# A change to a kernel

A Trainium2 kernel in Tile for eight cores. Each change is traced through the code before it is run; then its result is given, and at the end why.

## The inputs

From the reference program:

~~~python
D_MODEL = 1024
BATCH = 1
SEQ = 1024
DEPTH = 2
HEAD_DIM = 64
N_HEADS_GDN = D_MODEL // 2 // HEAD_DIM
N_HEADS_RWKV = D_MODEL // 2 // HEAD_DIM
W_GDN = N_HEADS_GDN * HEAD_DIM
W_RWKV = N_HEADS_RWKV * HEAD_DIM
CONV_WIDTH = 4
GDN_CHUNK = 64
RWKV_DECAY_LORA = 64
RWKV_ICLR_LORA = 64
RWKV_GATE_LORA = 128
RWKV_GN_EPS = 64e-5
RWKV_IN = 3 * W_RWKV + RWKV_DECAY_LORA + RWKV_ICLR_LORA + RWKV_GATE_LORA
AB_IN = 4 * W_GDN + 2 * N_HEADS_GDN + RWKV_IN
AB_SPLITS = [3 * W_GDN, 4 * W_GDN, 4 * W_GDN + N_HEADS_GDN, 4 * W_GDN + 2 * N_HEADS_GDN]
RWKV_SPLITS = [W_RWKV, 2 * W_RWKV, 3 * W_RWKV, 3 * W_RWKV + RWKV_DECAY_LORA,
               3 * W_RWKV + RWKV_DECAY_LORA + RWKV_ICLR_LORA]
N_HEADS_RET = 8
RET_KEY_DIM = D_MODEL // N_HEADS_RET
RET_VAL_DIM = 2 * RET_KEY_DIM
W_RET_V = N_HEADS_RET * RET_VAL_DIM
RET_IN = 2 * D_MODEL + 2 * W_RET_V
RET_SPLITS = [D_MODEL, 2 * D_MODEL, 2 * D_MODEL + W_RET_V]
RET_CHUNK = 128
RET_GN_EPS = 1e-6
D_FF = 4 * D_MODEL
~~~

The reference program's inputs, by name, type and shape, before any split over the cores:

~~~text
x: bfloat16 [1, 1024, 1024]
norm_mix_pre: bfloat16 [2, 1024]
norm_mix_post: bfloat16 [2, 1024]
norm_mlp_pre: bfloat16 [2, 1024]
norm_mlp_post: bfloat16 [2, 1024]
mlp_w_up: bfloat16 [2, 1024, 4096]
mlp_w_down: bfloat16 [2, 4096, 1024]
ab_w_in: bfloat16 [1, 1024, 3856]
gdn_conv_w: bfloat16 [1, 4, 1536]
gdn_a_log: bfloat16 [1, 8]
gdn_dt_bias: bfloat16 [1, 8]
gdn_norm_w: bfloat16 [1, 64]
rwkv_mu: bfloat16 [1, 1792]
rwkv_w0: bfloat16 [1, 512]
rwkv_w2: bfloat16 [1, 64, 512]
rwkv_a0: bfloat16 [1, 512]
rwkv_a2: bfloat16 [1, 64, 512]
rwkv_g2: bfloat16 [1, 128, 512]
rwkv_k_k: bfloat16 [1, 512]
rwkv_k_a: bfloat16 [1, 512]
rwkv_r_k: bfloat16 [1, 8, 64]
rwkv_ln_w: bfloat16 [1, 512]
rwkv_ln_b: bfloat16 [1, 512]
ab_w_out: bfloat16 [1, 1024, 1024]
ret_w_in: bfloat16 [1, 1024, 6144]
ret_gn_w: bfloat16 [1, 2048]
ret_w_out: bfloat16 [1, 2048, 1024]
~~~

## The kernel

This version passes the check below. Parts that the changes do not touch are left out, as marked.

~~~python
import numpy as np
import ml_dtypes
from concourse import mybir
import concourse.bass as bass
from concourse.kernels.custom_comms import mesh
F32 = mybir.dt.float32
BF = mybir.dt.bfloat16
A = mybir.AluOpType
AF = mybir.ActivationFunctionType
AX = mybir.AxisListType
GROUPS = [list(range(8))]
EM5 = float(np.exp(-0.5))
# ... lines 13 to 25 left out
def _consts():
# ... lines 27 to 30 left out
    ident = np.eye(128)
# ... lines 32 to 50 left out
        perm[2 * j + 1, 2 * j] = -1.0
        perm[2 * j, 2 * j + 1] = 1.0
    bits["perm"] = perm
    bits["caus"] = (i[:, None] <= i[None, :])
    off, o, arrs = {}, 0, []
    for k, v in bits.items():
        v = np.asarray(v, np.float32)
        off[k] = (o, o + v.shape[1])
        o += v.shape[1]
        arrs.append(v)
    cb = np.concatenate(arrs, 1).astype(ml_dtypes.bfloat16)
    sel = np.zeros((8, 8 * 128))
    for n in range(8):
        sel[n, n * 128:(n + 1) * 128] = 1.0
# ... lines 65 to 75 stand in the diff
    th = (np.arange(1024, dtype=np.float32)[None, :] * ang[:, None]).astype(np.float64)
    cs = np.repeat(np.cos(th), 2, 0)
    sn = np.repeat(np.sin(th), 2, 0)
    rope = np.concatenate([cs, sn], 1)
    lg = np.log1p(-np.exp2(-5.0 - np.arange(8)))
# ... lines 81 to 87 stand in the diff
    V, S, G, PE = nc.vector, nc.scalar, nc.gpsimd, nc.tensor
    cn, off = _consts()
    cd = {k: nc.inline_tensor(v, name="cst_" + k) for k, v in cn.items()}
    rope_d, gam_d = cd["rope"], cd["gam"]
    pid = nc.sync.partition_id()
    out_d = outs[0]
    strict, last = [False], {}
    def hold(fn):
        def call(*args, **kw):
            i = fn(*args, **kw)
            if strict[0]:
                e = i.ins.engine
                if e in last:
                    order(i, last[e])
                last[e] = i
            return i
        return call
    TT, TS, STT, CP, RED, CPR = [hold(f) for f in (V.tensor_tensor, V.tensor_scalar, V.scalar_tensor_tensor, V.tensor_copy, V.tensor_reduce, V.copy_predicated)]
    MM, TR = hold(PE.matmul), hold(PE.transpose)
    SC, SACT, STAB = hold(S.copy), hold(S.activation), hold(S.preload_act_table_set)
    GT, GTS, GCP = hold(G.tensor_tensor), hold(G.tensor_scalar), hold(G.tensor_copy)
    DMA = nc.sync.dma_start
    def after(dma, inst):
        tc.add_manual_dep(dma.ins, inst.ins.name, mybir.DependencyInfo(mybir.DependencyClass.Sync, mybir.DependencyReason.DATA), reason="keep the queue free")
    NOSYNC = mybir.DependencyInfo(mybir.DependencyClass.NoSync, mybir.DependencyReason.DATA)
    def order(a, b):
        tc.add_manual_dep(a.ins, b.ins.name, NOSYNC, reason="issue order")
    tab_now, tab_users = [], []
    def ACT(out, in_, func, **kw):
        i = SACT(out, in_, func, **kw)
        if func in (AF.Ln, AF.Exp, AF.Silu, AF.Tanh):
            if tab_now:
                tc.add_manual_dep(i.ins, tab_now[-1].ins.name, NOSYNC, reason="table set")
            tab_users.append(i)
        return i
    def table(name):
        p = STAB(name)
        for u in tab_users:
            tc.add_manual_dep(p.ins, u.ins.name, NOSYNC, reason="table set")
        tab_users.clear()
        tab_now.append(p)
    LNEXP, SILU = "natural_log_exp_and_others", "silu_and_others"
    from contextlib import ExitStack
    with ExitStack() as es:
        CP_ = es.enter_context(tc.sbuf_pool(name="cst", bufs=1))
        RG = es.enter_context(tc.sbuf_pool(name="ring", bufs=6))
        psx = ExitStack()
        psp = [psx.enter_context(tc.psum_pool(name="ps0", bufs=2))]
        def ps32(tag="pa"):
            return psp[0].tile([128, 512], F32, tag=tag, name="L%d_" % __import__("sys")._getframe(1).f_lineno)
        def ps16(tag="pa"):
            return psp[0].tile([128, 1024], BF, tag=tag, name="L%d_" % __import__("sys")._getframe(1).f_lineno)
        cb = CP_.tile([128, cn["cb"].shape[1]], BF, name="cb")
        identt = CP_.tile([128, 128], BF, name="identt")
        ident = identt[:]
        def C(k):
            return cb[:, off[k][0]:off[k][1]]
        mh = CP_.tile([128, 16], F32, name="mh")
        G.memset(mh[:], -0.5)
        eps6 = CP_.tile([128, 1], F32, name="eps6")
# ... lines 148 to 157 left out
        def ring(src, gate=None):
# ... lines 159 to 174 left out
        def rstd(P, ss, np_=128, n=1, scale=1.0 / 1024, eps=None, name="rst"):
# ... lines 176 to 185 left out
        def fl(t):
            return t.rearrange("p a b -> p (a b)")
# ... lines 188 to 192 left out
        def post(P, f, wpost, scl):
            ss = P.tile([128, 2], F32, name="jss")
            tmp = P.tile([128, 1024], F32, name="jtmp")
            for i in range(2):
                sq = P.tile([128, 512], BF, name="jsq", tag="jsc", bufs=2)
# ... lines 198 to 210 left out
        def junction(P, f, wpost, hin, scl, wpre):
# ... lines 212 to 230 left out
            sq = P.tile([128, 1024], BF, name="jsq2")
# ... lines 232 to 261 left out
            return f
        with tc.sbuf_pool(name="m0", bufs=1) as P:
            esG = ExitStack()
            PG = esG.enter_context(tc.sbuf_pool(name="m0g", bufs=1))
            PB = esG.enter_context(tc.sbuf_pool(name="m0b", bufs=1))
            esA = ExitStack()
            PA = esA.enter_context(tc.sbuf_pool(name="m0a", bufs=1))
            PEr = esA.enter_context(tc.sbuf_pool(name="m0e", bufs=1))
            rA = RG.tile([128, 2, 8, 4, 128], BF, tag="ring", name="rgA")
            rB = RG.tile([128, 8192], BF, tag="ring", name="rgB")
            rC = RG.tile([128, 8192], BF, tag="ring", name="rgC")
            uTh0 = [rA[:, i] for i in range(2)]
            cols = {}
            def carve(t, n):
# ... lines 276 to 285 stand in the diff
            g2 = carve(rC, 512)
            wr = ins["ab_w_in"][0].rearrange("(k p) c -> p k c", p=128)
            xf = ins["x"][0]
            nc.scalar.dma_start(out=ident, in_=cd["id"][:, :])
            nrow = carve(rC, 128)[0:32]
            nc.scalar.dma_start(out=nrow[0:16], in_=ins["norm_mix_pre"].rearrange("l (k p) -> (l k) p", p=128))
            nc.scalar.dma_start(out=nrow[16:32], in_=ins["norm_mlp_pre"].rearrange("l (k p) -> (l k) p", p=128))
            mu = PA.tile([128, 4], BF, name="mu")
            mud = ins["rwkv_mu"].rearrange("o c -> c o")
            with nc.allow_non_contiguous_dma("small columns"):
                nc.scalar.dma_start(out=mu[:, 2:4], in_=ins["rwkv_mu"][0, 1536:1792].rearrange("(a p) -> p a", p=128))
            x8 = carve(rC, 1024)[0:8]
            oh = PA.tile([8, 1], BF, name="oh")
            DMA(out=xown[:], in_=xf[bass.ds(pid * 128, 128), :])
            DMA(out=x8, in_=xf.rearrange("(n t) d -> n t d", t=128)[:, 127, :])
            with nc.allow_non_contiguous_dma("one column"):
                DMA(out=oh[:], in_=cd["prev"][bass.ds(pid, 1), :, :].rearrange("o a b -> (o a) b"))
# ... lines 303 to 314 stand in the diff
            rows = P.tile([128, 6, 64], BF, name="rows")
            colc = P.tile([128, 5], F32, name="colc")
            sel = P.tile([128, 8 * 128], BF, name="sel")
            G.memset(sel[:], 0.0)
            late_loads = []
            def wload(T, j, o):
                return DMA(out=win[T][:, :, j * 64:(j + 1) * 64], in_=wr[:, :, bass.ds(pid * 64 + o, 64)])
            DMA(out=winl, in_=wr[:, :, 3600:3856])
            DMA(out=w2p[0:64, 0, :], in_=ins["rwkv_w2"][0])
            DMA(out=w2p[64:128, 1, :], in_=ins["rwkv_a2"][0])
# ... lines 325 to 356 stand in the diff
            for nm in ("norm_mix_post", "norm_mlp_post"):
                wn[nm, 0] = bcrow(CP_, ins[nm][0], 1024, "%s%d" % (nm, 0), nc.sync)
            def rb(i, n=8):
                return rows[:, i, :].unsqueeze(1).to_broadcast([128, n, 64])
            def cb3(ap, n=8):
                return ap.unsqueeze(2).to_broadcast([128, n, 64])
            wcol = CP_.tile([128, 4, 8], BF, name="wcol")
            p = ps16("pb")
            PE.transpose(p[:, 0:32], nrow, ident[0:32, 0:32])
            CP(wcol[:].rearrange("p a b -> p (a b)"), p[:, 0:32])
            def norm_rows(x, np_, nm):
                sqd = PA.tile([128, 1024], BF, name="sqd")
                ss = PA.tile([128, 2], F32, name="xss", bufs=2)
                ACT(sqd[0:np_, 0:512], x[:, 0:512], AF.Square, accum_out=ss[0:np_, 0:1])
                STT(out=sqd[0:np_, 512:1024], in0=x[:, 512:1024], scalar=1.0, in1=x[:, 512:1024], op0=A.mult, op1=A.mult, accum_out=ss[0:np_, 1:2])
# ... lines 372 to 379 left out
            def proj_mm(T, pp, kh_, h):
                m = MT_[T]
                for k in range(4 * kh_, 4 * kh_ + 4):
                    i = MM(pp[h][0:m, :], lhsT=win[T][:, k, :], rhs=uTh0[k // 4][:, 4 * h:4 * h + 4, k % 4, :], start=(k == 0), stop=(k == 7))
                return i
            def proj_cp(T, pp):
                m = MT_[T]
                for h in range(2):
                    (CP if h == 0 else SC)(pc[T][0:m, 3 + 512 * h:515 + 512 * h], pp[h][0:m, :])
# ... lines 389 to 397 left out
            exchange([(uTh0[i].rearrange("p r k t -> p r (k t)"), uo[:, 4 * i:4 * i + 4].rearrange("p k t -> p (k t)")) for i in range(2)], repeat="R p f -> S p R f")
            u8 = norm_rows(x8, 8, 8)
            table(SILU)
            strict[0] = True
            uown = PA.tile([128, 8, 129], BF, name="uown", tag="xu", bufs=2)
            p = ps32("pb")
            for k in range(8):
                MM(p[:, k:k + 1], lhsT=u8[0:8, k * 128:(k + 1) * 128], rhs=oh[:], start=True, stop=True)
            uin = CP(uown[:, :, 1:129], uo[:])
            TT(out=uown[:, :, 0:1], in0=p[:, 0:8].unsqueeze(2), in1=wcol[:, 0, :].unsqueeze(2), op=A.mult)
            for d in late_loads:
                after(d, uin)
            p = ps32("pb")
            for j in range(2):
                for k in range(8):
# ... lines 413 to 420 stand in the diff
                STT(out=xs[:, j], in0=xs[:, j], scalar=mu[:, 2 + j:3 + j], in1=rp[:, j, 1:129], op0=A.mult, op1=A.add)
            lin = PA.tile([128, 128], BF, name="lin")
# ... lines 423 to 428 stand in the diff
            for j in range(2):
                p = ps32("pb")
                MM(p[:], lhsT=ones1[:], rhs=wa0[0:1, j, :], start=True, stop=False)
                MM(p[:], lhsT=lin[:], rhs=w2p[:, j, :], start=False, stop=True)
                dst = thf[:] if j == 0 else ls[:, :, 128:192]
                ACT(dst, p[:].rearrange("p (a b) -> p a b", b=64), AF.Tanh, scale=0.5)
            CP(ls[:, :, 0:64], thf[:])
            TT(out=ls[:, :, 64:128], in0=thf[:], in1=ls[:, :, 0:64], op=A.subtract)
# ... lines 437 to 450 stand in the diff
            gmB = PB.tile([128, 8, 128], BF, name="gmB")
            for t in (Xr, gmA, gmB):
                G.memset(t[:], 0.0)
            kv = P.tile([128, 8, 128], BF, name="kv")
            qz = P.tile([128, 8, 128], BF, name="qz")
            rkr = P.tile([128, 8, 128], BF, name="rkr")
            vr = P.tile([128, 8, 64], BF, name="vr")
            ba = P.tile([128, 8, 2], F32, name="ba")
            def conv(T, dst, b):
                p = ps32("pa")
                for i in range(4):
                    n = b * 4 + i
# ... lines 463 to 478 stand in the diff
            gate_inst = GTS(out=an[:], in0=ta, scalar1=-0.5, scalar2=-0.5, op0=A.mult, op1=A.add)
            am = PEr.tile([128, 8, 64], BF, name="am")
            GTS(out=am[:], in0=ta, scalar1=0.5, scalar2=-0.5, op0=A.mult, op1=A.add)
# ... lines 482 to 516 stand in the diff
            rt = PB.tile([128, 8, 64], BF, name="rt")
            kt = PEr.tile([128, 8, 64], BF, name="kt", tag="kkr")
            bt = PEr.tile([128, 8, 64], BF, name="bt", tag="sqr")
            kh = PB.tile([128, 8, 64], BF, name="kh")
# ... lines 521 to 585 stand in the diff
                Xd = PI.tile([128, 8, 128], BF, name="Xd", tag="Xd" + nm)
                for b in range(2):
                    TT(out=Xd[:, b * 4:b * 4 + 4], in0=Xall(b), in1=C("blk").unsqueeze(1).to_broadcast([128, 4, 128]), op=A.mult)
                cur = None
                for s in LVL:
                    p = ps32(tag)
                    for n in range(8):
                        MM(p[:, n * 32:n * 32 + 32], lhsT=Xd[:, n, :], rhs=id32 if cur is None else cur[:, n, :], start=True, stop=True)
                    Z = PI.tile([128, 8, 32], BF, name="Z", tag="Zi" + nm, bufs=2)
                    TT(out=Z[:], in0=p[:, 0:256].rearrange("p (a b) -> p a b", b=32), in1=C("lv%d" % s).unsqueeze(1).to_broadcast([128, 8, 32]), op=A.mult)
                    new = PI.tile([128, 8, 32], BF, name="Ui", tag="Ui" + nm, bufs=2)
                    if cur is None:
                        TT(out=new[:], in0=Z[:], in1=id32.unsqueeze(1).to_broadcast([128, 8, 32]), op=A.add)
# ... lines 599 to 607 left out
                    T = PI.tile([128, 8, 32], BF, name="Ti", tag="Ti" + nm, bufs=2)
# ... lines 609 to 615 left out
                for r in (slice(0, 32), slice(32, 64)):
                    G.tensor_copy(T64[r, :, r], T[r])
                p = ps32(tag)
                for n in range(8):
                    for r1 in (0, 64):
                        a, b = slice(r1, r1 + 32), slice(r1 + 32, r1 + 64)
                        MM(p[a, n * 32:n * 32 + 32], lhsT=X(n)[b, a], rhs=cur[b, n, :], start=True, stop=True, tile_position=(r1 + 32, r1))
                V1 = PI.tile([128, 8, 32], BF, name="V1", tag="Zi" + nm, bufs=2)
                for r1, cp in ((64, CP), (0, S.copy)):
                    cp(fl(V1[r1:r1 + 32]), p[r1:r1 + 32, 0:256])
                p = ps32(tag)
                for n in range(8):
                    for r1 in (0, 64):
                        a = slice(r1, r1 + 32)
                        MM(p[a, n * 32:n * 32 + 32], lhsT=T[a, n, :], rhs=V1[a, n, :], start=True, stop=True, tile_position=(r1, r1))
                    MM(p[32:64, 256 + n * 32:256 + n * 32 + 32], lhsT=V1[0:32, n, :], rhs=T[0:32, n, :], start=True, stop=True, tile_position=(0, 32))
# ... lines 632 to 638 stand in the diff
                for b, cp in ((0, CP), (1, S.copy)):
                    cp(fl(V2[:, b * 4:b * 4 + 4]), p[0:64, b * 256:b * 256 + 256])
                p = ps32(tag)
                for n in range(8):
                    o = slice(n * 64, n * 64 + 64)
                    MM(p[0:64, o], lhsT=T64[:, n, :], rhs=V2[:, n, :], start=True, stop=True)
# ... lines 645 to 723 stand in the diff
            to_cm(2, kt, CP)
            to_cm(1, rt, S.copy)
            for b in range(4):
                p = ps32("pb")
                for i in range(2):
                    n = b * 2 + i
                    MM(p[:, i * 256:(i + 1) * 256], lhsT=rcm[:, n, 2, :], rhs=fl(rcm[:, n, 0:2, :]), start=True, stop=True)
                V.copy_predicated(out=gmA[:, b * 2:b * 2 + 2].rearrange("p a b c -> p a (b c)"), mask=C("mrw").bitcast(u16)[:, 0:256].unsqueeze(1).to_broadcast([128, 2, 256]),
                                  data=p[:].rearrange("p (a b) -> p a b", b=256))
            p = ps32("pb")
            for n in range(8):
                MM(p[:, n * 64:(n + 1) * 64], lhsT=gmA[:, n, 0, :], rhs=vr[:, n, :], start=True, stop=True)
            S.copy(Rr[:, :, 64:128], p[:].rearrange("p (a b) -> p a b", b=64))
            for b in range(2):
                p = ps32("pb")
# ... lines 739 to 743 left out
            GT(out=kh[:], in0=kp[:], in1=e_ha[:], op=A.mult)
            GT(out=bh[:], in0=bn[:], in1=e_ha[:], op=A.mult)
            dgr = PB.tile([64, 8, 64], F32, name="dgr")
            GT(out=dgr[:], in0=identf.unsqueeze(1).to_broadcast([64, 8, 64]), in1=Dr[:].unsqueeze(2).to_broadcast([64, 8, 64]), op=A.mult)
            Rg = PB.tile([128, 8, 128], BF, name="Rg")
            qe = PB.tile([128, 8, 64], BF, name="qe")
            kd = PB.tile([128, 8, 64], BF, name="kd")
            gz = PB.tile([128, 8, 64], BF, name="gz")
            sb8 = PB.tile([128, 8], F32, name="sb8")
            TT(out=sb8[:], in0=es_[:, 0:8], in1=nbeta[:], op=A.mult)
            GT(out=Rg[:, :, 0:64], in0=kv[:, :, 0:64], in1=cb3(sb8[:]), op=A.mult)
            GT(out=Rg[:, :, 64:128], in0=kv[:, :, 64:128], in1=cb3(beta[:]), op=A.mult)
            GT(out=kd[:], in0=kv[:, :, 0:64], in1=cb3(es_[:, 8:16]), op=A.mult)
            dgg = PB.tile([64, 8, 64], F32, name="dgg")
            GT(out=dgg[:], in0=identf.unsqueeze(1).to_broadcast([64, 8, 64]), in1=bd[:].unsqueeze(2).to_broadcast([64, 8, 64]), op=A.mult)
# ... lines 759 to 775 stand in the diff
                    MM(p[:, i * 128:(i + 1) * 128], lhsT=gcm[:, 0, n, :], rhs=gcm[:, 1, n, :], start=True, stop=True)
                TT(out=fl(atT[:, b * 4:b * 4 + 4]), in0=p[:], in1=fl(Eu[:, b * 4:b * 4 + 4]), op=A.mult)
            GT(out=qe[:], in0=qz[:, :, 0:64], in1=cb3(es_[:, 16:24]), op=A.mult)
            GT(out=gz[:], in0=qz[:, :, 64:128], in1=rb(4), op=A.mult)
            rk1 = PEr.tile([128, 8, 64], BF, name="rk1", tag="sqr")
            GT(out=rk1[:], in0=r_, in1=kp[:], op=A.mult)
            GT(out=rk1[:], in0=rk1[:], in1=rb(5), op=A.mult)
            bon = PB.tile([128, 8], F32, name="bon")
            V.tensor_reduce(out=bon[:], in_=rk1[:], axis=AX.X, op=A.add)
            lwg = PB.tile([128, 8, 64], BF, name="lwg")
            tg = PB.tile([128, 8, 64], BF, name="tg")
            GT(out=lwg[:], in0=gate, in1=rb(2), op=A.mult)
            GT(out=tg[:], in0=vr[:], in1=cb3(bon[:]), op=A.mult)
            GT(out=tg[:], in0=tg[:], in1=rb(3), op=A.add)
# ... lines 790 to 1061 left out
~~~

## The check

Each version is built for the chip and then run in the instruction-level simulator with its race detector on. The run must end, and the outputs must be finite and agree with the reference within bounds. A version can fail by a data race, a semaphore race, a deadlock, NaN or inf, wrong values, a read of memory that it has not written, or a refusal by the build. The simulator fills memory that was never written with NaN and refuses most reads of bytes that still belong to an earlier tile. Tile gives a tile its slot at its first write; tiles of one tag take their slots in the order in which the code first writes them, while other ready work may be reordered; a deadlock over slots is found when the kernel is built.

## Change 1, to the kernel above

~~~diff
--- before.py
+++ after.py
@@ -65,11 +65,8 @@
     t = i
     colc = np.stack([-0.5 * EM5 * (t + 1), -0.5 * EM5 * t, 0.5 * EM5 * (t + 1),
                      -0.5 * EM5 * (127 - t), np.full(128, -0.5 * EM5 * 128)], 1).astype(np.float32)
-    bsel = np.zeros((8, 16, 2))
     prev = np.zeros((8, 8, 1))
     for p in range(8):
-        bsel[p, p, 0] = 1.0
-        bsel[p, 8 + p, 1] = 1.0
         if p:
             prev[p, p - 1, 0] = 1.0
     ang = (1.0 / (10000.0 ** np.linspace(0.0, 1.0, 64))).astype(np.float32)
@@ -81,7 +78,7 @@
     tt = np.arange(1024) + 1
     gam = np.concatenate([np.exp(lg[:, None] * tt), np.exp(-lg[:, None] * tt) * 128 ** -0.5], 1)
     bf = ml_dtypes.bfloat16
-    return dict(id=ident.astype(bf), cb=cb, sel=sel.astype(bf), colc=colc, bsel=bsel.astype(bf), prev=prev.astype(bf),
+    return dict(id=ident.astype(bf), cb=cb, sel=sel.astype(bf), colc=colc, prev=prev.astype(bf),
                 rope=rope.astype(bf), gam=gam.astype(bf)), off
 def kernel(tc, ins, outs):
     nc = tc.nc
@@ -276,10 +273,12 @@
                 o = cols.get(id(t), 0)
                 cols[id(t)] = o + n
                 return t[:, o:o + n]
-            MT_ = [128, 128, 128, 80]
+            MT_ = [128, 128, 128, 64]
             win = [carve(rB, 8 * m).rearrange("p (k m) -> p k m", m=m) for m in MT_]
             winl = carve(rB, 2048).rearrange("p (k m) -> p k m", m=256)
-            ls = carve(rB, 2048).rearrange("p (k m) -> p k m", m=256)
+            lsf = carve(rB, 2080)
+            ls = lsf.rearrange("p (k m) -> p k m", m=260)
+            wba = carve(rB, 128).rearrange("p (k m) -> p k m", m=16)
             pc = [carve(rC, 1028) for _ in range(4)]
             w2p = carve(rC, 1024).rearrange("p (a b) -> p a b", b=512)
             wa0 = carve(rC, 1024).rearrange("p (a b) -> p a b", b=512)
@@ -303,12 +302,11 @@
             ones1 = PA.tile([1, 128], BF, name="ones1")
             G.memset(ones1[:], 1.0)
             cw = PA.tile([128, 2, 4], BF, name="cw")
-            dg3 = PA.tile([128, 2, 66], BF, name="dg3")
+            dg3 = PA.tile([64, 2, 64], BF, name="dg3")
             dgc = PA.tile([128, 2, 4, 128], BF, name="dgc")
             dg2 = PA.tile([128, 2, 128], BF, name="dg2")
             G.memset(cw[:], 0.0)
             G.memset(cw[64:128, 1, 3:4], 1.0)
-            G.memset(dg3[:], 0.0)
             G.memset(w2p[64:128, 0, :], 0.0)
             G.memset(w2p[0:64, 1, :], 0.0)
             ab = P.tile([128, 2], BF, name="ab")
@@ -325,32 +323,31 @@
             DMA(out=wa0[0:1, 0, :], in_=ins["rwkv_w0"][:, :])
             DMA(out=wa0[0:1, 1, :], in_=ins["rwkv_a0"][:, :])
             DMA(out=g2, in_=ins["rwkv_g2"][0])
-            wload(2, 0, 2064)
-            wload(2, 1, 2576)
             LL = late_loads.append
+            DMA(out=wba, in_=wr[:, :, 2048:2064])
             with nc.allow_non_contiguous_dma("small columns"):
+                cwd = ins["gdn_conv_w"][0].rearrange("j c -> c j")
+                DMA(out=cw[0:64, 0, :], in_=cwd[bass.ds(pid * 64 + 512, 64), :])
+                DMA(out=cw[64:128, 0, :], in_=cwd[bass.ds(pid * 64 + 1024, 64), :])
+                DMA(out=cw[0:64, 1, :], in_=cwd[bass.ds(pid * 64, 64), :])
+                wload(0, 0, 512)
+                wload(0, 1, 1024)
                 DMA(out=mu[0:64, 0:1], in_=mud[bass.ds(pid * 64, 64), :])
                 DMA(out=mu[64:128, 0:1], in_=mud[bass.ds(pid * 64 + 512, 64), :])
-                LL(wload(3, 0, 3088))
-                LL(DMA(out=win[3][:, :, 64:80], in_=wr[:, :, 2048:2064]))
+                LL(wload(2, 0, 2064))
+                LL(wload(2, 1, 2576))
                 LL(DMA(out=cb[:], in_=cd["cb"][:, :]))
-                LL(DMA(out=mu[0:64, 1:2], in_=mud[bass.ds(pid * 64 + 1024, 64), :]))
-                LL(DMA(out=dg3[64:80, 1, 64:66], in_=cd["bsel"][bass.ds(pid, 1), :, :].rearrange("o a b -> (o a) b")))
+                LL(DMA(out=colc[:], in_=cd["colc"][:, :]))
                 LL(DMA(out=rows[:, 1, :], in_=ins["rwkv_k_a"][0].partition_broadcast(128)))
                 LL(DMA(out=rows[:, 0, :], in_=ins["rwkv_k_k"][0].partition_broadcast(128)))
-                LL(DMA(out=colc[:], in_=cd["colc"][:, :]))
-                LL(wload(0, 0, 512))
-                LL(wload(0, 1, 1024))
                 LL(DMA(out=ab[:, 0:1], in_=ins["gdn_a_log"][0].partition_broadcast(128)))
                 LL(DMA(out=ab[:, 1:2], in_=ins["gdn_dt_bias"][0].partition_broadcast(128)))
-                cwd = ins["gdn_conv_w"][0].rearrange("j c -> c j")
-                LL(DMA(out=cw[0:64, 0, :], in_=cwd[bass.ds(pid * 64 + 512, 64), :]))
-                LL(DMA(out=cw[64:128, 0, :], in_=cwd[bass.ds(pid * 64 + 1024, 64), :]))
-                LL(DMA(out=cw[0:64, 1, :], in_=cwd[bass.ds(pid * 64, 64), :]))
+                LL(DMA(out=sel[0:8], in_=cd["sel"][:, :]))
+                LL(DMA(out=sel[32:40], in_=cd["sel"][:, :]))
+                LL(DMA(out=mu[0:64, 1:2], in_=mud[bass.ds(pid * 64 + 1024, 64), :]))
+                LL(wload(3, 0, 3088))
             LL(wload(1, 0, 0))
             LL(wload(1, 1, 1536))
-            LL(DMA(out=sel[0:8], in_=cd["sel"][:, :]))
-            LL(DMA(out=sel[32:40], in_=cd["sel"][:, :]))
             for i, nm in ((2, "rwkv_ln_w"), (3, "rwkv_ln_b"), (4, "gdn_norm_w")):
                 LL(DMA(out=rows[:, i, :], in_=ins[nm][0].partition_broadcast(128)))
             LL(DMA(out=rows[:, 5, :], in_=ins["rwkv_r_k"][0, 0].partition_broadcast(128)))
@@ -413,8 +410,11 @@
                     MM(p[:, j * 256:j * 256 + 129], lhsT=winl[:, k, j * 128:(j + 1) * 128], rhs=uown[:, k, :], start=(k == 0), stop=(k == 7))
             rp = PA.tile([128, 2, 129], F32, name="rp", tag="xu", bufs=2)
             CP(rp[:], p[:].rearrange("p (a b) -> p a b", b=256)[:, :, 0:129])
-            pp2 = [ps32("pa"), ps32("pa")]
-            proj_mm(2, pp2, 0, 0)
+            pp0 = [ps32("pa"), ps32("pa")]
+            q = ps32("pb")
+            for k in range(8):
+                MM(q[:, 0:16], lhsT=uown[:, k, 1:129], rhs=wba[:, k, :], start=(k == 0), stop=(k == 7))
+            proj_mm(0, pp0, 0, 0)
             xs = PA.tile([128, 2, 128], F32, name="xs", tag="xu", bufs=2)
             TT(out=xs[:], in0=rp[:, :, 0:128], in1=rp[:, :, 1:129], op=A.subtract)
             for j in range(2):
@@ -423,6 +423,9 @@
             gin = PA.tile([128, 128], BF, name="gin")
             ACT(lin[0:64], xs[0:64, 0], AF.Tanh)
             CP(lin[64:128], xs[64:128, 0])
+            qv = q[:, 0:16].rearrange("p (a b) -> p b a", a=2)
+            CP(ls[:, :, 256:258], qv)
+            TT(out=ls[:, :, 258:260], in0=qv, in1=ls[:, :, 256:258], op=A.subtract)
             ACT(gin[:], xs[:, 1], AF.Tanh, scale=0.5)
             TS(out=gin[:], in0=gin[:], scalar1=0.5, scalar2=0.5, op0=A.mult, op1=A.add)
             thf = PA.tile([128, 8, 64], F32, name="thf", tag="sqd")
@@ -437,14 +440,15 @@
             p = ps32("pb")
             MM(p[:], lhsT=gin[:], rhs=g2, start=True, stop=True)
             SC(ls[:, :, 192:256], p[:].rearrange("p (a b) -> p a b", b=64))
-            table(LNEXP)
-            lr = P.tile([128, 8, 256], BF, name="lr")
+            for T in range(2):
+                GT(out=dgc[:, T], in0=ident.unsqueeze(1).to_broadcast([128, 4, 128]), in1=cw[:, T, :].unsqueeze(2).to_broadcast([128, 4, 128]), op=A.mult)
+            lr = P.tile([128, 8, 260], BF, name="lr")
             mesh.tile_mesh_alltoall_device(tc, lr[:], ls, replica_groups=GROUPS)
-            proj_mm(2, pp2, 0, 1)
+            proj_mm(0, pp0, 0, 1)
             TT(out=dg2[:, 0], in0=ident, in1=mu[:, 0:1].to_broadcast([128, 128]), op=A.mult)
             TT(out=dg2[:, 1], in0=ident, in1=dg2[:, 0], op=A.subtract)
-            proj_mm(2, pp2, 1, 0)
-            proj_mm(2, pp2, 1, 1)
+            proj_mm(0, pp0, 1, 0)
+            proj_mm(0, pp0, 1, 1)
             cf = PG.tile([128, 448], F32, name="cf")
             Xr = PB.tile([128, 8, 128], BF, name="Xr", tag="Xr")
             gmA = PB.tile([128, 8, 2, 128], BF, name="gmA")
@@ -463,16 +467,10 @@
                     for j in range(4):
                         MM(p[:, i * 128:(i + 1) * 128], lhsT=pc[T][:, n * 128 + j:n * 128 + j + 128], rhs=dgc[:, T, j, :], start=(j == 0), stop=(j == 3))
                 ACT(fl(dst[:, b * 4:b * 4 + 4]), p[:], AF.Silu)
-            proj_cp(2, pp2)
-            pp3 = [ps32("pa"), ps32("pa")]
-            proj_mm(3, pp3, 0, 0)
-            for b in range(2):
-                p = ps32("pb")
-                for i in range(4):
-                    n = b * 4 + i
-                    for j in range(2):
-                        MM(p[:, i * 128:(i + 1) * 128], lhsT=pc[2][:, n * 128 + 2 + j:n * 128 + 130 + j], rhs=dg2[:, j, :], start=(j == 0), stop=(j == 1))
-                (SC if b == 0 else CP)(fl(rkr[:, b * 4:b * 4 + 4]), p[:])
+            proj_cp(0, pp0)
+            pp2 = [ps32("pa"), ps32("pa")]
+            proj_mm(2, pp2, 0, 0)
+            proj_mm(2, pp2, 0, 1)
             ta = lr[:, :, 128:192]
             gate = lr[:, :, 192:256]
             an = PEr.tile([128, 8, 64], BF, name="an")
@@ -482,35 +480,117 @@
             GT(out=am[:], in0=am[:], in1=rb(1), op=A.mult)
             GCP(cf[:, 0:320], cb[:, 0:320])
             GCP(cf[:, 320:448], ident)
-            for T in range(2):
-                GT(out=dgc[:, T], in0=ident.unsqueeze(1).to_broadcast([128, 4, 128]), in1=cw[:, T, :].unsqueeze(2).to_broadcast([128, 4, 128]), op=A.mult)
             pxs = []
-            for nm in ("tri_e", "tri_i", "tri_r"):
-                q = ps32("pi" if nm != "tri_r" else "pj")
+            def cum(nm, tag):
+                q = ps32(tag)
                 pxs.append(q)
                 MM(q[:], lhsT=C(nm), rhs=lr[:, :, 0:64], start=True, stop=False)
                 MM(q[:], lhsT=C(nm), rhs=lr[:, :, 64:128], start=False, stop=True)
-            px, pi, pr = pxs
-            pd = ps32("pj")
-            for n in range(8):
-                MM(pd[0:64, n:n + 1], lhsT=lr[:, n, 0:64], rhs=C("ones")[:, 0:1], start=True, stop=False)
-                MM(pd[0:64, n:n + 1], lhsT=lr[:, n, 64:128], rhs=C("ones")[:, 0:1], start=False, stop=True)
-            proj_mm(3, pp3, 0, 1)
+            cum("tri_e", "pi")
+            cum("tri_i", "pi")
+            proj_mm(2, pp2, 1, 0)
+            proj_mm(2, pp2, 1, 1)
+            proj_cp(2, pp2)
+            for b in range(2):
+                conv(0, kv, b)
+            table(LNEXP)
+            beta = PG.tile([128, 8], F32, name="beta")
+            TT(out=ba[:], in0=lr[:, :, 256:258], in1=lr[:, :, 258:260], op=A.add)
+            TS(out=beta[:], in0=ba[:, :, 0], scalar1=-1.0, scalar2=80.0, op0=A.mult, op1=A.min)
+            xa_ = PG.tile([128, 8], F32, name="xa_")
+            TT(out=xa_[:], in0=ba[:, :, 1], in1=ab[:, 1:2].to_broadcast([128, 8]), op=A.add)
+            nab = PG.tile([128, 8], F32, name="nab")
+            STT(out=nab[:], in0=xa_[:], scalar=-1.0, in1=xa_[:], op0=A.mult, op1=A.min)
+            ea = PG.tile([128, 1], F32, name="ea")
+            sp = PG.tile([128, 8], F32, name="sp")
+            gg = PG.tile([128, 8], F32, name="gg")
+            nbeta = PG.tile([128, 8], F32, name="nbeta")
+            ACT(sp[:], nab[:], AF.Exp)
+            ACT(ea[:], ab[:, 0:1], AF.Exp)
+            ACT(sp[:], sp[:], AF.Ln, bias=1.0)
+            ACT(beta[:], beta[:], AF.Exp)
+            for b in range(2):
+                p = ps32("pb")
+                for i in range(4):
+                    n = b * 4 + i
+                    for j in range(2):
+                        MM(p[:, i * 128:(i + 1) * 128], lhsT=pc[2][:, n * 128 + 2 + j:n * 128 + 130 + j], rhs=dg2[:, j, :], start=(j == 0), stop=(j == 1))
+                (SC if b == 0 else CP)(fl(rkr[:, b * 4:b * 4 + 4]), p[:])
+            STT(out=gg[:], in0=xa_[:], scalar=0.0, in1=sp[:], op0=A.max, op1=A.add)
+            TS(out=gg[:], in0=gg[:], scalar1=ea[:], scalar2=-1.0, op0=A.mult, op1=A.mult)
             e_in = PEr.tile([128, 8, 64], BF, name="e_in")
             e_ex = PEr.tile([128, 8, 64], BF, name="e_ex")
             e_mi = PEr.tile([128, 8, 64], BF, name="e_mi")
             e_ha = PEr.tile([128, 8, 64], BF, name="e_ha")
-            ACT(fl(e_ex[:]), px[:], AF.Exp, scale=-0.5 * EM5, bias=colc[:, 1:2])
-            ACT(fl(e_mi[:]), pi[:], AF.Exp, scale=0.5 * EM5, bias=colc[:, 2:3])
+            px, pi = pxs
             r_ = rkr[:, :, 0:64]
             kr = rkr[:, :, 64:128]
             kkr = PEr.tile([128, 8, 64], BF, name="kkr")
+            sq = PEr.tile([128, 8, 64], BF, name="sqr")
+            ssr = PB.tile([128, 8], F32, name="ssr")
+            gcm = PG.tile([64, 2, 8, 128], BF, name="gcm")
+            ssg = PG.tile([128, 16], F32, name="ssg")
+            lnr = PG.tile([128, 16], F32, name="lnr")
+            rAB = PG.tile([128, 16], F32, name="rAB")
+            es_ = PG.tile([128, 24], F32, name="es_")
+            sx = PG.tile([128, 16], F32, name="sx")
+            nrA = PG.tile([128, 8], F32, name="nrA")
+            gcs = PG.tile([128, 16], F32, name="gcs")
+            bd = PG.tile([64, 8], F32, name="bd")
+            sqg = [PG.tile([128, 8, 64], BF, name="sqg%d" % j, tag=("V2g", "sqg1")[j]) for j in range(2)]
+            def key_sq(j, src):
+                o = slice(8 * j, 8 * j + 8)
+                TT(out=sqg[j][:], in0=src[:, :, 0:64], in1=src[:, :, 0:64], op=A.mult)
+                RED(out=ssg[:, o], in_=sqg[j][:], axis=AX.X, op=A.add)
+            def key_cm(j, src, cp):
+                p = ps16("pa")
+                for n in range(8):
+                    TR(p[0:64, n * 128:(n + 1) * 128], src[:, n, 0:64], ident)
+                cp(fl(gcm[:, j]), p[0:64, :])
+            def decay_rows(j):
+                o = slice(8 * j, 8 * j + 8)
+                pgt = ps32("pa")
+                TR(pgt[0:8, 0:128], rAB[:, o], cf[:, 320:448])
+                MM(pgt[32:40, 0:128], lhsT=rAB[:, o], rhs=cf[:, 320:448], start=True, stop=True, tile_position=(0, 32))
+                ghl = PG.tile([40, 128], BF, name="ghl", tag="ghl%d" % j)
+                G.memset(ghl[:], 0.0)
+                CP(ghl[0:8, :], pgt[0:8, 0:128])
+                TT(out=ghl[32:40, :], in0=pgt[32:40, 0:128], in1=ghl[0:8, :], op=A.subtract)
+                return ghl
+            def decay(b, nm, dst, ghl, scale, bias):
+                p = ps32("pa")
+                MM(p[:], lhsT=ident, rhs=C(nm).unsqueeze(1).to_broadcast([128, 4, 128]), start=True, stop=False, skip_group_check=True)
+                for i in range(4):
+                    so_ = (b * 4 + i) * 128
+                    MM(p[:, i * 128:(i + 1) * 128], lhsT=sel[0:40, so_:so_ + 128], rhs=ghl[:], start=False, stop=True, skip_group_check=True)
+                for i in range(4):
+                    n = b * 4 + i
+                    ACT(dst[:, n, :], p[:, i * 128:(i + 1) * 128], AF.Exp, scale=scale, bias=bias[:, n:n + 1])
+            ACT(fl(e_ex[:]), px[:], AF.Exp, scale=-0.5 * EM5, bias=colc[:, 1:2])
+            key_sq(0, kv)
+            pg = ps32("pi")
+            MM(pg[:, 0:8], lhsT=cf[:, 0:128], rhs=gg[:], start=True, stop=True)
+            MM(pg[:, 8:16], lhsT=cf[:, 128:256], rhs=gg[:], start=True, stop=True)
+            MM(pg[0:64, 16:24], lhsT=cf[:, 256:320], rhs=gg[:], start=True, stop=True)
+            ACT(lnr[:, 0:8], ssg[:, 0:8], AF.Ln, bias=eps6[:])
+            CP(gcs[:], pg[:, 0:16])
+            STT(out=rAB[:, 0:8], in0=lnr[:, 0:8], scalar=0.5, in1=gcs[:, 0:8], op0=A.mult, op1=A.add)
+            STT(out=sx[:, 0:8], in0=lnr[:, 0:8], scalar=-0.5, in1=gcs[:, 0:8], op0=A.mult, op1=A.add)
             TT(out=kkr[:], in0=kr, in1=rb(0), op=A.mult)
-            sq = PEr.tile([128, 8, 64], BF, name="sqr")
+            ghl0 = decay_rows(0)
             TT(out=sq[:], in0=kkr[:], in1=kkr[:], op=A.mult)
-            ssr = PB.tile([128, 8], F32, name="ssr")
             RED(out=ssr[:], in_=sq[:], axis=AX.X, op=A.add)
+            key_cm(0, kv, SC)
             rr = rstd(PB, ssr[:], 128, 8, 1.0)
+            ACT(fl(e_mi[:]), pi[:], AF.Exp, scale=0.5 * EM5, bias=colc[:, 2:3])
+            cum("tri_r", "pj")
+            pr = pxs[2]
+            El = PG.tile([128, 8, 128], BF, name="El", tag="Zg")
+            Eu = PG.tile([128, 8, 128], BF, name="Eu", tag="Tg")
+            Xg = PG.tile([128, 8, 128], BF, name="Xg")
+            atT = PG.tile([128, 8, 128], BF, name="atT")
+            for b in range(2):
+                decay(b, "negl", El, ghl0, -1.0, sx)
             kk = PEr.tile([128, 8, 64], BF, name="kk")
             bn = an
             Rr = PB.tile([128, 8, 128], BF, name="Rr")
@@ -521,65 +601,47 @@
             bh = PB.tile([128, 8, 64], BF, name="bh")
             rcm = PEr.tile([64, 8, 4, 128], BF, name="rcm")
             kp = am
-            TT(out=dg3[0:64, 0, 0:64], in0=ident[0:64, 0:64], in1=mu[0:64, 1:2].to_broadcast([64, 64]), op=A.mult)
-            TT(out=dg3[0:64, 1, 0:64], in0=ident[0:64, 0:64], in1=dg3[0:64, 0, 0:64], op=A.subtract)
             TT(out=kk[:], in0=kkr[:], in1=cb3(rr[:]), op=A.mult)
             TT(out=Rr[:, :, 0:64], in0=kk[:], in1=e_ex[:], op=A.mult)
             TT(out=bn[:], in0=an[:], in1=kk[:], op=A.mult)
             TT(out=bt[:], in0=bn[:], in1=e_mi[:], op=A.mult)
-            ACT(fl(e_in[:]), pi[:], AF.Exp, scale=-0.5 * EM5, bias=colc[:, 0:1])
-            ACT(fl(e_ha[:]), pr[:], AF.Exp, scale=-0.5 * EM5, bias=colc[:, 3:4])
-            Dr = PB.tile([64, 8], F32, name="Dr")
-            ACT(Dr[:], pd[0:64, 0:8], AF.Exp, scale=-0.5 * EM5, bias=colc[0:64, 4:5])
+            TS(out=beta[:], in0=beta[:], scalar1=1.0, scalar2=None, op0=A.add)
+            nbeta_i = hold(V.reciprocal)(out=beta[:], in_=beta[:])
+            TS(out=nbeta[:], in0=beta[:], scalar1=-1.0, scalar2=None, op0=A.mult)
             def to_cm(j, src, cp):
                 p = ps16("pb")
                 for n in range(8):
                     TR(p[0:64, n * 128:(n + 1) * 128], src[:, n, 0:64], ident)
                 cp(rcm[:, :, j, :], p[0:64, :].rearrange("p (a b) -> p a b", b=128))
             u16 = mybir.dt.uint16
-            proj_mm(3, pp3, 1, 0)
             to_cm(0, Rr, CP)
-            to_cm(3, bt, SC)
-            proj_mm(3, pp3, 1, 1)
-            proj_cp(3, pp3)
-            pp0 = [ps32("pa"), ps32("pa")]
-            p0 = proj_mm(0, pp0, 0, 0)
-            for b in range(2):
+            def x_g(b):
+                p = ps32("pa")
+                for i in range(4):
+                    n = b * 4 + i
+                    MM(p[:, i * 128:(i + 1) * 128], lhsT=gcm[:, 0, n, :], rhs=gcm[:, 0, n, :], start=True, stop=True)
+                for i in range(4):
+                    n = b * 4 + i
+                    STT(out=Xg[:, n, :], in0=p[:, i * 128:(i + 1) * 128], scalar=nbeta[:, n:n + 1], in1=El[:, n, :], op0=A.mult, op1=A.mult)
+            def x_r(b):
                 p = ps32("pb")
                 for i in range(4):
                     n = b * 4 + i
                     MM(p[:, i * 128:(i + 1) * 128], lhsT=rcm[:, n, 0, :], rhs=rcm[:, n, 3, :], start=True, stop=True)
                 CPR(out=Xr[:, b * 4:b * 4 + 4], mask=C("mrw").bitcast(u16)[:, 384:512].unsqueeze(1).to_broadcast([128, 4, 128]),
                     data=p[:].rearrange("p (a b) -> p a b", b=128))
+            x_g(0)
+            to_cm(3, bt, SC)
+            x_g(1)
+            x_r(0)
+            x_r(1)
             strict[0] = False
-            for b in range(2):
-                p = ps32("pi")
-                for i in range(4):
-                    n = b * 4 + i
-                    for j in range(2):
-                        MM(p[:, i * 128:i * 128 + 66], lhsT=pc[3][0:80, n * 128 + 2 + j:n * 128 + 130 + j], rhs=dg3[0:80, j, :], start=(j == 0), stop=(j == 1))
-                pv = p[:].rearrange("p (a b) -> p a b", b=128)
-                CP(ba[:, b * 4:b * 4 + 4], pv[:, :, 64:66])
-                SC(vr[:, b * 4:b * 4 + 4], pv[:, :, 0:64])
-            beta = PG.tile([128, 8], F32, name="beta")
-            TS(out=beta[:], in0=ba[:, :, 0], scalar1=-1.0, scalar2=80.0, op0=A.mult, op1=A.min)
-            ACT(beta[:], beta[:], AF.Exp)
-            TS(out=beta[:], in0=beta[:], scalar1=1.0, scalar2=None, op0=A.add)
-            V.reciprocal(out=beta[:], in_=beta[:])
-            nbeta = PG.tile([128, 8], F32, name="nbeta")
-            TS(out=nbeta[:], in0=beta[:], scalar1=-1.0, scalar2=None, op0=A.mult)
-            xa_ = PG.tile([128, 8], F32, name="xa_")
-            TT(out=xa_[:], in0=ba[:, :, 1], in1=ab[:, 1:2].to_broadcast([128, 8]), op=A.add)
-            nab = PG.tile([128, 8], F32, name="nab")
-            STT(out=nab[:], in0=xa_[:], scalar=-1.0, in1=xa_[:], op0=A.mult, op1=A.min)
-            ea = PG.tile([128, 1], F32, name="ea")
-            ACT(ea[:], ab[:, 0:1], AF.Exp)
-            sp = PG.tile([128, 8], F32, name="sp")
-            ACT(sp[:], nab[:], AF.Exp)
-            ACT(sp[:], sp[:], AF.Ln, bias=1.0)
-            gg = PG.tile([128, 8], F32, name="gg")
-            STT(out=gg[:], in0=xa_[:], scalar=0.0, in1=sp[:], op0=A.max, op1=A.add)
-            TS(out=gg[:], in0=gg[:], scalar1=ea[:], scalar2=-1.0, op0=A.mult, op1=A.mult)
+            ACT(bd[:], pg[0:64, 16:24], AF.Exp)
+            STT(out=sx[:, 8:16], in0=lnr[:, 0:8], scalar=-0.5, in1=gcs[:, 8:16], op0=A.mult, op1=A.add)
+            TS(out=nrA[:], in0=rAB[:, 0:8], scalar1=-1.0, scalar2=None, op0=A.mult)
+            ACT(es_[:, 0:16], sx[:], AF.Exp)
+            TT(out=dg3[:, 0], in0=ident[0:64, 0:64], in1=mu[0:64, 1:2].to_broadcast([64, 64]), op=A.mult)
+            TT(out=dg3[:, 1], in0=ident[0:64, 0:64], in1=dg3[:, 0], op=A.subtract)
             identf = cf[0:64, 320:384]
             id32 = C("id32")
             def inverse(nm, PI, X, Xall, tag):
@@ -632,7 +694,7 @@
                 for r1, cp in ((64, CP), (0, S.copy)):
                     cp(U[r1:r1 + 32, :, r1 + 32:r1 + 64], p[r1:r1 + 32, 0:256].rearrange("p (a b) -> p a b", b=32))
                 CP(T64[32:64, :, 0:32], p[32:64, 256:512].rearrange("p (a b) -> p a b", b=32))
-                V2 = PI.tile([64, 8, 64], BF, name="V2", tag="sqq" if nm == "g" else "V2r")
+                V2 = PI.tile([64, 8, 64], BF, name="V2", tag="V2" + nm)
                 p = ps32(tag)
                 for n in range(8):
                     MM(p[0:64, n * 64:n * 64 + 64], lhsT=X(n)[64:128, 0:64], rhs=U[64:128, n, 64:128], start=True, stop=True)
@@ -645,79 +707,27 @@
                 for b, cp in ((0, CP), (1, S.copy)):
                     cp(U[0:64, b * 4:b * 4 + 4, 64:128], p[0:64, b * 256:b * 256 + 256].rearrange("p (a b) -> p a b", b=64))
                 return U
+            Ug = inverse("g", PG, lambda n: Xg[:, n, :], lambda b: Xg[:, b * 4:b * 4 + 4], "pi")
             Ur = inverse("r", PB, lambda n: Xr[:, n, :], lambda b: Xr[:, b * 4:b * 4 + 4], "pj")
-            table(SILU)
-            for kh_, h in ((0, 1), (1, 0), (1, 1)):
-                p0 = proj_mm(0, pp0, kh_, h)
-            proj_cp(0, pp0)
+            ACT(fl(e_in[:]), pi[:], AF.Exp, scale=-0.5 * EM5, bias=colc[:, 0:1])
+            ACT(fl(e_ha[:]), pr[:], AF.Exp, scale=-0.5 * EM5, bias=colc[:, 3:4])
+            pd = ps32("pb")
+            for n in range(8):
+                MM(pd[0:64, n:n + 1], lhsT=lr[:, n, 0:64], rhs=C("ones")[:, 0:1], start=True, stop=False)
+                MM(pd[0:64, n:n + 1], lhsT=lr[:, n, 64:128], rhs=C("ones")[:, 0:1], start=False, stop=True)
+            Dr = PB.tile([64, 8], F32, name="Dr")
+            ACT(Dr[:], pd[0:64, 0:8], AF.Exp, scale=-0.5 * EM5, bias=colc[0:64, 4:5])
+            pp3 = [ps32("pa"), ps32("pa")]
+            for kh_, h in ((0, 0), (0, 1), (1, 0), (1, 1)):
+                proj_mm(3, pp3, kh_, h)
+            proj_cp(3, pp3)
             for b in range(2):
-                conv(0, kv, b)
-            table(LNEXP)
-            pg = ps32("pa")
-            MM(pg[:, 0:8], lhsT=cf[:, 0:128], rhs=gg[:], start=True, stop=True)
-            MM(pg[:, 8:16], lhsT=cf[:, 128:256], rhs=gg[:], start=True, stop=True)
-            MM(pg[0:64, 16:24], lhsT=cf[:, 256:320], rhs=gg[:], start=True, stop=True)
-            gcs = PG.tile([128, 16], F32, name="gcs")
-            CP(gcs[:], pg[:, 0:16])
-            bd = PG.tile([64, 8], F32, name="bd")
-            ACT(bd[:], pg[0:64, 16:24], AF.Exp)
-            gcm = PG.tile([64, 2, 8, 128], BF, name="gcm")
-            ssg = PG.tile([128, 16], F32, name="ssg")
-            lnr = PG.tile([128, 16], F32, name="lnr")
-            rAB = PG.tile([128, 16], F32, name="rAB")
-            es_ = PG.tile([128, 24], F32, name="es_")
-            sx = PG.tile([128, 16], F32, name="sx")
-            def key_norm(j, src):
-                o = slice(8 * j, 8 * j + 8)
-                sq = PG.tile([128, 8, 64], BF, name="sqg", tag="sqq")
-                TT(out=sq[:], in0=src[:, :, 0:64], in1=src[:, :, 0:64], op=A.mult)
-                V.tensor_reduce(out=ssg[:, o], in_=sq[:], axis=AX.X, op=A.add)
-                ACT(lnr[:, o], ssg[:, o], AF.Ln, bias=eps6[:])
-                p = ps16("pa")
-                for n in range(8):
-                    PE.transpose(p[0:64, n * 128:(n + 1) * 128], src[:, n, 0:64], ident)
-                (CP if j == 0 else S.copy)(fl(gcm[:, j]), p[0:64, :])
-            def decay_rows(j):
-                o = slice(8 * j, 8 * j + 8)
-                pgt = ps32("pa")
-                PE.transpose(pgt[0:8, 0:128], rAB[:, o], cf[:, 320:448])
-                MM(pgt[32:40, 0:128], lhsT=rAB[:, o], rhs=cf[:, 320:448], start=True, stop=True, tile_position=(0, 32))
-                ghl = PG.tile([40, 128], BF, name="ghl", bufs=2)
-                G.memset(ghl[:], 0.0)
-                CP(ghl[0:8, :], pgt[0:8, 0:128])
-                TT(out=ghl[32:40, :], in0=pgt[32:40, 0:128], in1=ghl[0:8, :], op=A.subtract)
-                return ghl
-            def decay(nm, dst, ghl, scale, bias):
-                for b in range(2):
-                    p = ps32("pa")
-                    MM(p[:], lhsT=ident, rhs=C(nm).unsqueeze(1).to_broadcast([128, 4, 128]), start=True, stop=False, skip_group_check=True)
-                    for i in range(4):
-                        so_ = (b * 4 + i) * 128
-                        MM(p[:, i * 128:(i + 1) * 128], lhsT=sel[0:40, so_:so_ + 128], rhs=ghl[:], start=False, stop=True, skip_group_check=True)
-                    for i in range(4):
-                        n = b * 4 + i
-                        ACT(dst[:, n, :], p[:, i * 128:(i + 1) * 128], AF.Exp, scale=scale, bias=bias[:, n:n + 1])
-            key_norm(0, kv)
-            STT(out=rAB[:, 0:8], in0=lnr[:, 0:8], scalar=0.5, in1=gcs[:, 0:8], op0=A.mult, op1=A.add)
-            STT(out=sx[:, 0:8], in0=lnr[:, 0:8], scalar=-0.5, in1=gcs[:, 0:8], op0=A.mult, op1=A.add)
-            STT(out=sx[:, 8:16], in0=lnr[:, 0:8], scalar=-0.5, in1=gcs[:, 8:16], op0=A.mult, op1=A.add)
-            El = PG.tile([128, 8, 128], BF, name="El", tag="Zg")
-            Eu = PG.tile([128, 8, 128], BF, name="Eu", tag="Tg")
-            Xg = PG.tile([128, 8, 128], BF, name="Xg")
-            atT = PG.tile([128, 8, 128], BF, name="atT")
-            decay("negl", El, decay_rows(0), -1.0, sx)
-            for b in range(2):
-                p = ps32("pa")
+                p = ps32("pb")
                 for i in range(4):
                     n = b * 4 + i
-                    MM(p[:, i * 128:(i + 1) * 128], lhsT=gcm[:, 0, n, :], rhs=gcm[:, 0, n, :], start=True, stop=True)
-                for i in range(4):
-                    n = b * 4 + i
-                    STT(out=Xg[:, n, :], in0=p[:, i * 128:(i + 1) * 128], scalar=nbeta[:, n:n + 1], in1=El[:, n, :], op0=A.mult, op1=A.mult)
-            nrA = PG.tile([128, 8], F32, name="nrA")
-            TS(out=nrA[:], in0=rAB[:, 0:8], scalar1=-1.0, scalar2=None, op0=A.mult)
-            ACT(es_[:, 0:16], sx[:], AF.Exp)
-            Ug = inverse("g", PG, lambda n: Xg[:, n, :], lambda b: Xg[:, b * 4:b * 4 + 4], "pi")
+                    for j in range(2):
+                        MM(p[:, i * 64:i * 64 + 64], lhsT=pc[3][0:64, n * 128 + 2 + j:n * 128 + 130 + j], rhs=dg3[:, j, :], start=(j == 0), stop=(j == 1))
+                SC(vr[:, b * 4:b * 4 + 4], p[:, 0:256].rearrange("p (a b) -> p a b", b=64))
             STT(out=kp[:], in0=am[:], scalar=1.0, in1=kr, op0=A.add, op1=A.mult)
             TT(out=kt[:], in0=kp[:], in1=e_mi[:], op=A.mult)
             TT(out=rt[:], in0=r_, in1=e_in[:], op=A.mult)
@@ -759,17 +769,20 @@
             table(SILU)
             pp1 = [ps32("pa"), ps32("pa")]
             for kh_, h in ((0, 0), (0, 1), (1, 0), (1, 1)):
-                order(proj_mm(1, pp1, kh_, h), p0)
+                proj_mm(1, pp1, kh_, h)
             proj_cp(1, pp1)
             for b in range(2):
                 conv(1, qz, b)
             table(LNEXP)
-            key_norm(1, qz)
+            key_sq(1, qz)
+            ACT(lnr[:, 8:16], ssg[:, 8:16], AF.Ln, bias=eps6[:])
+            key_cm(1, qz, SC)
             TS(out=lnr[:, 8:16], in0=lnr[:, 8:16], scalar1=-0.5, scalar2=-float(np.log(8.0)), op0=A.mult, op1=A.add)
             TT(out=rAB[:, 8:16], in0=gcs[:, 0:8], in1=lnr[:, 8:16], op=A.add)
             ACT(es_[:, 16:24], rAB[:, 8:16], AF.Exp)
-            decay("negu", Eu, decay_rows(1), 1.0, nrA)
+            ghl1 = decay_rows(1)
             for b in range(2):
+                decay(b, "negu", Eu, ghl1, 1.0, nrA)
                 p = ps32("pa")
                 for i in range(4):
                     n = b * 4 + i
~~~

### Trace

1. The hunks in order.
- `bsel` leaves `_consts`.
- `MT_[3]` goes 80 to 64, `ls` grows to 260 columns, and `wba` is carved from `rB`.
- `dg3` becomes `[64, 2, 64]`, and its memset goes.
- Loads are reordered: `cw` and `win[0]` early, `win[2]` late, `wba` new.
- `q` (tag `pb`) computes beta/alpha. `proj_mm(0)` replaces `proj_mm(2)` before the exchange.
- `ls[:, :, 256:260]` is written, `dgc` is built earlier, and `lr` is 260 wide.
- conv(0), the `negl` decay of the g branch and `x_g` move into the strict region. Tags are `V2g`, `sqg1`, `ghl0`, `ghl1`.
- The g inverse comes before the r inverse. `e_in`, `e_ha`, `pd`, projection 3 and `vr` follow them.
- `key_norm` is split, and the `p0` order edge goes.

2. Ring space. `rB` holds 8192 elements. The wins take 3*1024 + 512 = 3584, `winl` brings 5632, `lsf` 7712 and `wba` 7840. `rC` is unchanged at 4*1028 + 1024 + 1024 + 512 + 128 + 1024 = 7824. Both fit.

3. Does the new beta/alpha path carry the right columns? Columns 2048:2064 hold eight b and eight a values. `MM(q[:, 0:16], lhsT=uown[:, k, 1:129], rhs=wba[:, k, :]...)` gives [128 tokens, 16]. `"p (a b) -> p b a", a=2` yields [p, 8, 2], with slot r holding (col r, col 8+r). The old `bsel[p, p, 0]` and `bsel[p, 8 + p, 1]` picked the same pair. The high part goes to 256:258 and the remainder to 258:260, and the receiver adds them. The subtraction reads one PSUM operand, `qv`, and one SBUF operand, which is legal. All 260 columns of `ls` are written before `tile_mesh_alltoall_device`: 0:64, 64:128, 128:192, 192:256, 256:260. The body of that call is not printed; its arguments keep their form, and only the row length changes.

4. Tag `xu` has two buffers; in the strict region `uown`, `rp` and `xs` use it. `xs` needs the slot of `uown`, which `q` now also reads. The `q` matmuls precede `proj_mm(0, pp0, 0, 0)` on the PE and wait only on `uown`, `wba` and a `pb` slot. That slot comes free from the small product that the `uown` TT reads. No cycle arises there.

5. First reads of moved operands. `win[0]` and `cw` are loaded early, after the memsets of `cw`. `dgc` is built by `GT` after them, before conv(0). `win[2]` waits on `uin` and is first read after `proj_cp(0, pp0)`. Could a late load depend on something behind its own reader? `uin` is the copy of `uo`, long before, so no. `dg3` no longer needs zeroing: both halves are written over [64, 64], and the matmul reads `pc[3][0:64]` with `dg3[:, j, :]`, K = 64 on both sides. `proj_cp(3)` writes exactly those 64 rows. The memsets of the leading `pc` columns are not printed.

6. Strict region, tag `pa`, two slots. `pp0` takes both; `proj_cp(0)` reads both, then `pp2` takes both; `proj_cp(2)` frees them for two conv tiles. Then come `pgt`, `key_cm`, decay b=0, decay b=1, `x_g(0)` and `x_g(1)`. Each is evacuated before the tile two later: `pgt` by the two `ghl` writes, `key_cm` by `SC`, decay by Exp. On the PE each tile's matmuls stand in the same order, so no PE instruction waits for an evacuation whose input is a later PE instruction.

7. Tag `pi`. `px` and `pi` take both slots; `pg` is third and needs `e_ex` to have read `px`. On ScalarE `e_ex` follows the sp/ea/beta calls and the `rkr` copy. These need the `rkr` matmuls, which precede `pg` on the PE, and vector work that needs `lr`. The Ln of `ssg` comes after `e_ex` and needs `key_sq`, which precedes `CP(gcs...)` on VectorE. The chain closes without a loop.

8. `pi` is then held until `e_in`, which stands after both inverses, while `inverse("g", ..., "pi")` wants that tag. Does this deadlock? `strict[0] = False` comes first, so `e_in` has no queue edge to the inverse. It needs `pi`, `colc`, its own slot and the loaded table set, all independent of the inverse. It may be scheduled as soon as the inverse lacks a slot. `pg` is freed by `bd`, which is likewise free. `pr` in `pj` with `e_ha` is the same case.

9. Strict VectorE/PE/ScalarE at the end. `rAB[:, 0:8]` is written before `decay_rows(0)`. `El` for n = 0, 3, 7 is written by Exp from `sx[:, n]`, filled before. `nbeta` follows the reciprocal and precedes `x_g`. `to_cm(0)` is copied on VectorE before the `x_g(0)` STTs, and its transposes precede those matmuls on the PE. `to_cm(3, bt, SC)` lies between. `x_r` comes last, with `rcm` 0 and 3 filled.

10. SBUF tags. `sqr`: `sq`, then `bt` after the RED, then `rk1` after the transposes of `bt`. `kkr`: `kkr`, then `kt` after `kk`. `V2g`: `sqg[0]`, written in `key_sq(0)`, then V2; `sqg[1]` has its own tag. `El` and `Eu` keep tags `Zg` and `Tg`; the other users of those tags are not printed, but `El` still precedes the inverse and `Eu` still follows it. Growth is about 1 KiB in PG and 64 bytes in `lr`; the total cannot be formed.

11. Tables. Tanh runs under `SILU`; conv(0) Silu precedes `table(LNEXP)`; every Exp and Ln after it depends on that load. `e_in`, `e_ha` and `Dr` are users before the next `table(SILU)`, which waits for them. The Trainium skill's ScalarE page says a set with both exp and ln exists, so one load serves.

12. PSUM flags. `pg` and `pd` keep their matmuls, and `q` accumulates alone in its bank. The `vr` groups run one after another in disjoint columns, so the PSUM page's warning about a second start clearing an open group is not met.

13. No fault follows from the printed lines. The riskiest access is the `pi` slot held across the g inverse, closed by `strict[0] = False` ahead of the free `e_in`. Residual risk lies in the wider exchange row and the unseen space total. The forecast is that the version will pass.

Verdict before the run: it passes the check (chance of passing: 80 in 100).

### Result

The version passed the check.

## Why change 1 passed

A near version produced NaN or inf:

~~~text
concourse.bass_interp.WorkerFailure: Worker process crashed during simulation: 1 (exit code 1), 2 (exit code 1), 4 (exit code 1), 6 (exit code 1), 7 (exit code 1), 8 (exit code 1)
Worker 1 raised bass_rust.NonfiniteError: rgB_130 has 1 nan elements, 0.0030048076923076925%
(The other workers' errors are in this exception's `raised`, and on stderr.)
~~~

From that version to this one:

~~~diff
--- before.py
+++ after.py
@@ -424,5 +424,7 @@
             ACT(lin[0:64], xs[0:64, 0], AF.Tanh)
             CP(lin[64:128], xs[64:128, 0])
-            CP(lsf.bitcast(F32).rearrange("p (k m) -> p k m", m=130)[:, :, 128:130], q[:, 0:16].rearrange("p (a b) -> p b a", a=2))
+            qv = q[:, 0:16].rearrange("p (a b) -> p b a", a=2)
+            CP(ls[:, :, 256:258], qv)
+            TT(out=ls[:, :, 258:260], in0=qv, in1=ls[:, :, 256:258], op=A.subtract)
             ACT(gin[:], xs[:, 1], AF.Tanh, scale=0.5)
             TS(out=gin[:], in0=gin[:], scalar1=0.5, scalar2=0.5, op0=A.mult, op1=A.add)
@@ -458,5 +460,5 @@
             rkr = P.tile([128, 8, 128], BF, name="rkr")
             vr = P.tile([128, 8, 64], BF, name="vr")
-            ba = lr[:].rearrange("p a b -> p (a b)").bitcast(F32).rearrange("p (k m) -> p k m", m=130)[:, :, 128:130]
+            ba = P.tile([128, 8, 2], F32, name="ba")
             def conv(T, dst, b):
                 p = ps32("pa")
@@ -494,4 +496,5 @@
             table(LNEXP)
             beta = PG.tile([128, 8], F32, name="beta")
+            TT(out=ba[:], in0=lr[:, :, 256:258], in1=lr[:, :, 258:260], op=A.add)
             TS(out=beta[:], in0=ba[:, :, 0], scalar1=-1.0, scalar2=80.0, op0=A.mult, op1=A.min)
             xa_ = PG.tile([128, 8], F32, name="xa_")
~~~

The delicate place is the four new columns of `ls`, which carry beta and alpha through a bf16 exchange. The passing code writes `CP(ls[:, :, 256:258], qv)` and then the remainder with `TT(out=ls[:, :, 258:260], in0=qv, in1=ls[:, :, 256:258], op=A.subtract)`. Each element is a real bf16 number, and `TT(out=ba[:], in0=lr[:, :, 256:258], in1=lr[:, :, 258:260], op=A.add)` joins the pair in fp32.

The near version stored raw fp32 through `lsf.bitcast(F32)`. The exchange still took `ls` as bf16, so each fp32 appeared as two 16-bit elements. A low half is arbitrary mantissa bits; where its eight exponent bits are all ones and its fraction is not zero, it reads as NaN.

The message reports 1 NaN in `rgB_130`, 0.0030048%, which is 1 of 33280 = 128 * 260, one core's block of `ls`. Such a block holds 256 low halves, so about one with all-ones exponent bits is expected. The message names no instruction; the exchange's read is the likely one.

The rule, that a NaN pattern in this bf16 operand is refused, comes from the message. A bit-preserving copy on the chip would probably restore the fp32; not run.

The trace in hindsight. Step 3 decided it: the column pairing, the split into a high part and a remainder, all 260 columns written, and the sum at the receiver. It did not say why two bf16 parts are needed instead of one bitcast fp32. The recounts hold: 7840 and 7824 of 8192 elements, 64 bytes more for `lr`, about 1 KiB more in `PG`. The pass settles, for the build and simulator, the doubts about the unseen space total, the wider exchange row and the slots of `pi`. Steps 3, 5 and 10 leaned on left-out lines (the exchange body, the leading `pc` columns, other users of `Zg` and `Tg`) and said so.

To carry over. When a change packs fp32 values into a bf16 buffer that an exchange reads as bf16, check that every 16-bit element is a finite bf16 number; a high part plus a remainder keeps it so, a bitcast does not.
